# A change to a kernel

A Trainium2 kernel in Tile. Each change is traced through the code before it is run; then its result is given, and at the end why.

## The inputs

From the reference program:

~~~python
D_MODEL = 1024
BATCH = 1
SEQ = 512
DEPTH = 1
GRID_W = 64
CTX_LEN = 256
LRU_WIDTH = 512
LRU_BLOCKS = 8
LRU_BLOCK_W = LRU_WIDTH // LRU_BLOCKS
LRU_C = 8.0
CONV_W = 4
CONV_PAD_LO = 1
ATT_HEADS = 4
HEAD_DIM = 64
V_DIM = 2 * HEAD_DIM
QK_WIDTH = ATT_HEADS * 2 * HEAD_DIM
ATT_WIDTH = ATT_HEADS * V_DIM
MIX_WIDTH = LRU_WIDTH + ATT_WIDTH
IN_WIDTH = 2 * LRU_WIDTH + 2 * QK_WIDTH + ATT_WIDTH
ROPE_AXIS_DIM = HEAD_DIM // 2
ROPE_PAIRS = ROPE_AXIS_DIM // 2
ROPE_BASE = 10000.0
Q_BLOCK = 128
N_EXPERTS = 16
EC_FACTOR = 2
D_EXPERT = 2816
N_MOD = 6
EPS = 1e-6
kernel_name = "hybrid_rglru_diffattn_ecmoe_dit"
~~~

The reference program's inputs, by name, type and shape:

~~~text
x: float32 [1, 512, 1024]
c: float32 [1, 1024]
ctx: float32 [1, 256, 1024]
c_ctx: float32 [1024]
w_ada: float32 [1, 1024, 6144]
b_ada: float32 [1, 6144]
norm1_g: float32 [1, 1024]
norm2_g: float32 [1, 1024]
w_in: float32 [1, 1024, 2560]
conv_w: float32 [1, 4, 512]
conv_b: float32 [1, 512]
lru_wa: float32 [1, 2, 8, 64, 64]
lru_ba: float32 [1, 2, 8, 64]
lru_wi: float32 [1, 2, 8, 64, 64]
lru_bi: float32 [1, 2, 8, 64]
lru_lambda: float32 [1, 2, 512]
q_norm_g: float32 [1, 64]
k_norm_g: float32 [1, 64]
lambda_q1: float32 [1, 64]
lambda_k1: float32 [1, 64]
lambda_q2: float32 [1, 64]
lambda_k2: float32 [1, 64]
subln_g: float32 [1, 128]
w_out: float32 [1, 1024, 1024]
w_router: float32 [1, 1024, 16]
w_gate: float32 [1, 16, 1024, 2816]
w_up: float32 [1, 16, 1024, 2816]
w_down: float32 [1, 16, 2816, 1024]
~~~

## The kernel

This version passes the check below. Parts that the changes do not touch are left out, as marked.

~~~python
import math
from contextlib import ExitStack
import numpy as np
import concourse.bass as bass
import concourse.tile as tile
from concourse import mybir
from concourse._compat import with_exitstack
F32 = mybir.dt.float32
F32R = mybir.dt.float32r
I32 = mybir.dt.int32
AF = mybir.ActivationFunctionType
OP = mybir.AluOpType
AX = mybir.AxisListType
PSUM = bass.MemoryType.PSUM
D = 1024
S = 512
L = 256
T = S + L
KT = D // 128
LW = 512
NH = 4
NE = 16
CAP = 64
FE = 2816
NF = FE // 128
EPS = 1e-6
LAM0 = 0.8 - 0.6 * math.exp(-0.3 * 0)
RNG1 = 4
RNG2 = 3
RNG3 = 4
def bcast_rows(ap, n):
    return bass.AP(tensor=ap.tensor, offset=ap.offset, ap=[[0, n]] + [list(x) for x in ap.ap])
class Flow:
    SETS = {"Sigmoid": "sig", "Tanh": "sig", "Exp": "exp", "Sqrt": "sqrt", "Silu": "silu",
            "Gelu_apprx_tanh": "gelu"}
    def __init__(self, tc, nc):
# ... lines 37 to 47 left out
        self.boost = 0.0
    def proxy(self, e):
        flow = self
        class Proxy:
            def __getattr__(self, m):
                return lambda *a, **k: flow.add(e, m, a, k)
        return Proxy()
    @staticmethod
    def region(ap):
        (ps, pn), free = ap.ap[0], ap.ap[1:]
        p0, off = (ap.offset // ps, ap.offset % ps) if ps else (0, ap.offset)
# ... lines 59 to 72 left out
    def add(self, e, m, a, k, alt=()):
        AP = bass.AP
# ... lines 75 to 94 left out
    def copy(self, o, i):
        self.add("act", "activation", (o, i, AF.Copy), {}, [("vec", "tensor_copy", (o, i), {})])
    def tt(self, o, a, b, op):
        self.add("vec", "tensor_tensor", (o, a, b), {"op": op}, [("gp", "tensor_tensor", (o, a, b), {"op": op})])
# ... lines 99 to 135 left out
    def link(self, a, b, issue=False):
        if a is b or b["i"] in a["to"]:
            return
        if a["end"] is None:
            a["to"][b["i"]] = (b, issue)
            b["n"] += 1
        else:
            b["rt"] = max(b["rt"], self.after(a, b, issue))
    @staticmethod
    def after(a, b, issue):
        return a["st"] if issue else a["end"] + (0.06 if a["e"] == b["e"] else 0.2)
# ... lines 147 to 179 left out
    def flush(self):
# ... lines 181 to 193 left out
        for op in reversed(topo):
            c = min(v[3] for v in op["alt"].values())
            if op["e"] in ("sp", "aq"):
                c += 2.5 + op["bytes"] / 360e3
            op["lvl"] = op["boost"] + max([c, 0.0] + [s["lvl"] + (0.0 if issue else c)
                                                      for s, issue in op["to"].values()])
        ready = {e: [] for e in self.eng}
        def enter(o):
            for e in o["alt"]:
                ready[e].append(o)
# ... lines 204 to 206 left out
        order, left = [], len(ops)
        while left:
            best = None
            for e, lst in ready.items():
                if not lst:
                    continue
                f = self.free[e]
                m = None
                for o in lst:
                    st = max(f, o["rt"])
                    if e == "act" and o["set"] and o["set"] != self.act_set:
                        st += 1.3
                    key = (st if st > f + 0.05 else f, o["i"] if e in ("sp", "aq") else -o["lvl"])
                    if m is None or key < m[0]:
                        m = (key, o, st)
# ... lines 222 to 229 left out
            o["st"] = st
            if e in ("sp", "aq"):
                self.free[e] = st + o["cost"]
                beg = max(st + 1.5, self.dma_free)
                self.dma_free = beg + o["bytes"] / 360e3
                o["end"] = self.dma_free + 1.0
            else:
                o["end"] = self.free[e] = st + o["cost"]
                if e == "act" and o["set"]:
                    self.act_set = o["set"]
            order.append(o)
            for s, issue in o["to"].values():
                s["n"] -= 1
                s["rt"] = max(s["rt"], self.after(o, s, issue))
                if s["n"] == 0:
                    enter(s)
        with self.tc.manual_schedule():
            for o in order:
                getattr(self.eng[o["e"]], o["m"])(*o["a"], **o["k"])
        return order
@with_exitstack
def hybrid_block_kernel(ctx: ExitStack, tc: tile.TileContext, x, c, cx, c_ctx, w_ada, b_ada, norm1_g,
                        norm2_g, w_in, conv_w, conv_b, lru_wa, lru_ba, lru_wi, lru_bi, lru_lambda,
                        q_norm_g, k_norm_g, lambda_q1, lambda_k1, lambda_q2, lambda_k2, subln_g, w_out,
                        w_router, w_gate, w_up, w_down, rope, out):
    nc = tc.nc
    flow = Flow(tc, nc)
    act, vec, gp, pe, sp, aq = (flow.proxy(e) for e in ("act", "vec", "gp", "pe", "sp", "aq"))
    copy, tt = flow.copy, flow.tt
    def pool(name, bufs=1, **k):
        return tc.alloc_tile_pool(name=name, bufs=bufs, reuse_waits="tile", **k)
    P0 = pool("P0")
    P = pool("P")
    R1 = pool("R1")
    X = pool("X", side="right")
    M1 = pool("M1", side="right")
    A = pool("A")
    psA = pool("psA", space=PSUM)
    def ring1(shape, dt=F32):
        return R1.tile(shape, dt, name="ring1", tag="ring1", bufs=RNG1)
    def raw():
        return X.tile([128, D], F32, name="raw", tag="raw", bufs=4)
    def w4(shape):
        return M1.tile(shape, F32R, name="w4", tag="w4", bufs=6)
    def split(h, l, src):
        copy(h, src)
        tt(l, src, h.bitcast(F32), OP.subtract)
    pr = P.tile([128, 128], F32)
    rows = 0
    for src in (c, c_ctx, norm1_g, norm2_g, conv_w, conv_b, lru_ba, lru_bi, lru_lambda):
        n = int(np.prod(src.shape)) // 128
        aq.dma_start(pr[rows:rows + n, :], bass.AP(tensor=src.tensor, offset=src.offset, ap=[[128, n], [1, 128]]))
        rows += n
    xt = A.tile([128, 6, D], F32)
    for i in range(6):
        sp.dma_start(xt[:, i], x[i * 128:(i + 1) * 128] if i < 4 else cx[(i - 4) * 128:(i - 3) * 128])
    ij = P.tile([128, 128], I32)
    gp.iota(ij, pattern=[[1, 128]], base=0, channel_multiplier=-1)
    ident = P0.tile([128, 128], F32)
    vec.tensor_scalar(ident, ij, 0.0, None, op0=OP.is_equal)
    identr = P.tile([128, 128], F32R)
    vec.tensor_copy(identr, ident)
    half = P0.tile([128, 8], F32)
    vec.memset(half, -0.5)
    brow = P0.tile([128, 3, 512], F32)
    gp.memset(brow, 0.0)
    for g in range(4):
        aq.dma_start(brow[32 * g:32 * g + 2], bass.AP(tensor=b_ada.tensor, offset=b_ada.offset + g * 512,
                                                       ap=[[0, 2], [2048, 3], [1, 512]]))
    pst = psA.tile([128, 512], F32, name="sm")
    pe.transpose(pst[:, :rows], pr[:rows], ident[:rows, :rows])
    col = P0.tile([128, 80], F32)
    vec.tensor_copy(col[:, :rows], pst[:, :rows])
    c_c, cc_c, g1_c, g2_c = (col[:, 8 * i:8 * i + 8] for i in range(4))
    cw_c, cb_c, ba_c, bi_c, lam_c = col[:, 32:48], col[:, 48:52], col[:, 52:60], col[:, 60:68], col[:, 68:76]
    cs = P.tile([128, KT, 32], F32)
    gp.memset(cs, 0.0)
    act.activation(cs[:, :, 0], c_c, AF.Silu)
    act.activation(cs[:, :, 1], cc_c, AF.Silu)
    def mod_mm(m, k, g, w):
        pe.matmul(m[32 * g:32 * g + 32, :], cs[:, k, :], w, start=(k == 0), stop=(k == KT - 1), skip_group_check=True)
    def mod_fin(r, m):
        vec.tensor_tensor(brow[:, r, :], m, brow[:, r, :], op=OP.add)
    def mod_cols(r, pt):
        for j in range(4):
            pe.transpose(pt[:, j * 128:(j + 1) * 128], brow[:, r, j * 128:(j + 1) * 128], ident)
        return pt.rearrange("p (j g s) -> p s g j", j=4, g=4)
    def load_w_in(col0, between=None):
        whs, wls = [], []
        for q in range(2):
            if q and between:
                between()
            wr = raw().rearrange("p (k n) -> p k n", k=4)
            sp.dma_start(wr, w_in[q * 512:(q + 1) * 512, col0:col0 + 256].rearrange("(k p) n -> p k n", p=128))
            wh, wl = w4([128, 4, 256]), w4([128, 4, 256])
            split(wh, wl, wr)
            whs += [wh[:, i] for i in range(4)]
            wls += [wl[:, i] for i in range(4)]
        return whs, wls
    ss1 = P.tile([128, 6], F32)
    rs1 = P.tile([128, 6], F32)
    def rstd(o, ssum, n, w):
        gp.tensor_scalar(ssum, ssum, 1.0 / n, EPS, op0=OP.mult, op1=OP.add)
        gp.tensor_tensor(o, ssum, half[:, :w], op=OP.pow)
    sqj = A.tile([128, D], F32)
    for i in range(6):
        act.activation(sqj, xt[:, i, :], AF.Square, accum_out=ss1[:, i:i + 1])
    for i in (0, 2, 4):
        rstd(rs1[:, i:i + 2], ss1[:, i:i + 2], D, 2)
    for i in range(6):
        vec.tensor_scalar(xt[:, i, :], xt[:, i, :], rs1[:, i:i + 1], None, op0=OP.mult)
    xnT = A.tile([128, KT, T], F32)
    for k in range(KT):
        pb = psA.tile([128, 1024], F32, name="xT", bufs=3)
        for i in range(6):
            pe.transpose(pb[:, i * 128:(i + 1) * 128], xt[:, i, k * 128:(k + 1) * 128], ident)
        copy(xnT[:, k, :], pb[:, :T])
    m0 = psA.tile([128, 512], F32, name="m0")
    def mod0(ks):
        for k in ks:
            ta = A.tile([128, 2048], F32, name="ada", bufs=4)
            sp.dma_start(ta, w_ada[k * 128:(k + 1) * 128, :2048])
            for g in range(4):
                mod_mm(m0, k, g, ta[:, g * 512:(g + 1) * 512])
    mod0(range(6))
    W0 = load_w_in(1536, lambda: mod0((6, 7)))
    mod_fin(0, m0)
    mc = mod_cols(0, psA.tile([128, 512], F32, name="sm"))
    A1 = P.tile([128, 2, KT], F32)
    B1 = P.tile([128, 2, KT], F32)
    for s in range(2):
        vec.tensor_copy(B1[:, s].rearrange("p (g j) -> p g j", g=2), mc[:, s, 0:2])
        vec.scalar_tensor_tensor(A1[:, s].rearrange("p (g j) -> p g j", g=2), mc[:, s, 2:4], 1.0,
                                 g1_c.rearrange("p (g j) -> p g j", g=2), op0=OP.add, op1=OP.mult)
    hH, hL = [], []
    for i in range(2):
        h_, l_ = ring1([128, 4, T], F32R), ring1([128, 4, T], F32R)
        for k in range(4 * i, 4 * i + 4):
            flow.boost = 100.0 - k
            hH.append(h_[:, k % 4])
            hL.append(l_[:, k % 4])
            for s, sl in ((0, slice(0, S)), (1, slice(S, T))):
                act.activation(hH[k][:, sl], xnT[:, k, sl], AF.Identity, bias=B1[:, s, k:k + 1],
                               scale=A1[:, s, k:k + 1])
                vec.tensor_scalar(xnT[:, k, sl], xnT[:, k, sl], A1[:, s, k:k + 1], B1[:, s, k:k + 1],
                                  op0=OP.mult, op1=OP.add)
            tt(hL[k], xnT[:, k, :], hH[k].bitcast(F32), OP.subtract)
    flow.boost = 0.0
    flow.flush()
    psA.release()
    A.release()
    pb = pool("pb", space=PSUM)
    QK = pool("QK")
    LR = pool("LR")
    AT = pool("AT")
    def ac():
        return pb.tile([128, 512], F32, name="ac", tag="ac", bufs=3)
    def tr(dt=F32):
        return pb.tile([128, 512], dt, name="tr", tag="tr", bufs=1)
    def p3():
        return pb.tile([128, 3, 512], F32, name="p3", tag="p3", bufs=1).rearrange("p a n -> p (a n)")
    def pv_():
        return pb.tile([128, 512], F32, name="pv", tag="pv", bufs=1)
    def mm3(o, lh, ll, rh, rl, first, last):
        pe.matmul(o, lh, rh, start=first, stop=False, skip_group_check=True)
        pe.matmul(o, lh, rl, start=False, stop=False, skip_group_check=True)
        pe.matmul(o, ll, rh, start=False, stop=last, skip_group_check=True)
    def chan_chunk(w, with_ctx):
        wh, wl = w
        banks = [ac() for _ in range(3 if with_ctx else 2)]
        for q in range(2):
            ks = range(4 * q, 4 * q + 4)
            for j in range(2):
                ch = slice(j * 128, (j + 1) * 128)
                for k in ks:
                    mm3(banks[j], wh[k][:, ch], wl[k][:, ch], hH[k][:, :S], hL[k][:, :S], k == 0, k == KT - 1)
            if with_ctx:
                for j in range(2):
                    ch = slice(j * 128, (j + 1) * 128)
                    for k in ks:
                        mm3(banks[2][:, j * L:(j + 1) * L], wh[k][:, ch], wl[k][:, ch], hH[k][:, S:], hL[k][:, S:],
                            k == 0 and j == 0, k == KT - 1)
        return banks
    def tok_chunk(w, with_ctx, kouter=False):
        wh, wl = w
        n = 6 if with_ctx else 4
        banks = [ac() for _ in range(n // 2)]
        order = [(k, t) for k in range(KT) for t in range(n)] if kouter else \
            [(k, t) for q in range(2) for t in range(n) for k in range(4 * q, 4 * q + 4)]
        for k, t in order:
            ts = slice(t * 128, (t + 1) * 128)
            mm3(banks[t // 2][:, (t % 2) * 256:(t % 2 + 1) * 256], hH[k][:, ts], hL[k][:, ts], wh[k], wl[k],
                k == 0 and t % 2 == 0, k == KT - 1)
        return banks
    lru = M1.tile([128, 4, S], F32)
    att = M1.tile([128, 4, S], F32)
    A2 = P0.tile([128, KT], F32)
    B2 = P0.tile([128, KT], F32)
    mods = {}
    def mod_loads(r, k0, k1):
        if k0 == 0:
            mods[r] = pv_()
        flow.boost = 300.0
        for k in range(k0, k1):
            for i in range(2):
                ta = raw()
                sp.dma_start(ta, w_ada[k * 128:(k + 1) * 128, r * 2048 + i * 1024:r * 2048 + (i + 1) * 1024])
                for j in range(2):
                    mod_mm(mods[r], k, 2 * i + j, ta[:, j * 512:(j + 1) * 512])
        if k1 == KT:
            mod_fin(r, mods[r])
        flow.boost = 0.0
    W1 = load_w_in(1024)
    mod_loads(1, 0, 3)
    rp = QK.tile([128, 2, 4, 64], F32)
    sp.dma_start(rp, rope.rearrange("a (t p) d -> p a t d", p=128))
    gq = QK.tile([128, 2, 64], F32)
    gk = QK.tile([128, 2, 64], F32)
    for g_t, src in ((gq, q_norm_g), (gk, k_norm_g)):
        sp.dma_start(g_t[:, 0, :], bcast_rows(src, 128))
    lrow = AT.tile([1, 4, 64], F32)
    for i, src in enumerate((lambda_q1, lambda_k1, lambda_q2, lambda_k2)):
        sp.dma_start(lrow[:, i, :], bcast_rows(src, 1))
    sgr = AT.tile([128, 128], F32)
    sp.dma_start(sgr, bcast_rows(subln_g, 128))
    vec.tensor_scalar(gq[:, 0], gq[:, 0], 0.125, None, op0=OP.mult)
    tabs = []
    for g_t, nm in ((gq, "tq"), (gk, "tk")):
        for h in range(2):
            vec.tensor_copy(g_t[:, 1].rearrange("p (a h j) -> p a h j", a=2, h=2)[:, :, h],
                            g_t[:, 0].rearrange("p (a h j) -> p a h j", a=2, h=2)[:, :, 1 - h])
        tb = QK.tile([128, 2, 4, 64], F32, name=nm) if nm == "tq" else rp
        for a in range(2):
            vec.tensor_tensor(tb[:, a], rp[:, a], g_t[:, a][:, None, :].to_broadcast([128, 4, 64]), op=OP.mult)
        tabs.append(tb)
    tq, tk = tabs
    lsc = AT.tile([1, 64 + 4], F32)
    for i in range(2):
        vec.scalar_tensor_tensor(lsc[:, :64], lrow[:, 2 * i], 1.0, lrow[:, 2 * i + 1], op0=OP.mult, op1=OP.mult,
                                 accum_out=lsc[:, 64 + i:65 + i])
    act.activation(lsc[:, 64:66], lsc[:, 64:66], AF.Exp)
    vec.tensor_tensor(lsc[:, 66:67], lsc[:, 65:66], lsc[:, 64:65], op=OP.subtract)
    vec.tensor_scalar(lsc[:, 67:68], lsc[:, 66:67], -LAM0, None, op0=OP.add)
    nlam = AT.tile([128, 1], F32)
    gp.partition_broadcast(nlam, lsc[:, 67:68])
    vec.tensor_scalar(sgr, sgr, 1.0 - LAM0, None, op0=OP.mult)
    spc = LR.tile([128, 6, 8], F32)
    t0, t1, t2, t3, n8, p8 = (spc[:, i] for i in range(6))
    vec.tensor_scalar(t0, lam_c, -1.0, None, op0=OP.mult)
    vec.tensor_tensor(t1, t0, lam_c, op=OP.min)
    act.activation(t1, t1, AF.Exp)
    vec.tensor_scalar(t2, t1, 2.0, None, op0=OP.add)
    vec.reciprocal(t2, t2)
    vec.tensor_tensor(t1, t1, t2, op=OP.mult)
    vec.tensor_tensor(t2, t1, t1, op=OP.mult)
    vec.tensor_scalar(t3, t2, 1.0 / 17, 1.0 / 15, op0=OP.mult, op1=OP.add)
    for m in (13, 11, 9, 7, 5, 3, 1):
        vec.tensor_tensor(t3, t3, t2, op=OP.mult)
        vec.tensor_scalar(t3, t3, 1.0 / m, None, op0=OP.add)
    vec.tensor_tensor(t3, t3, t1, op=OP.mult)
    vec.tensor_scalar(t0, t0, 0.0, None, op0=OP.max)
    vec.scalar_tensor_tensor(t0, t3, 2.0, t0, op0=OP.mult, op1=OP.add)
    vec.tensor_scalar(n8, t0, -8.0, None, op0=OP.mult)
    vec.tensor_scalar(p8, t0, 8.0, None, op0=OP.mult)
    def load_bd(ct):
        bd = LR.tile([128, 2, 2, 128], F32, name="bd", bufs=2)
        gp.memset(bd, 0.0)
        for gi, src in ((0, lru_wa), (1, lru_wi)):
            for s in range(2):
                sp.dma_start(bd[s * 64:(s + 1) * 64, :, gi, s * 64:(s + 1) * 64],
                             src[:, 2 * ct + s].rearrange("d w v -> w d v"))
        return bd
    def lru_conv(hf, banks):
        res = []
        for j in range(2):
            ct = 2 * hf + j
            xc = LR.tile([128, T], F32, name="xc", bufs=2)
            w = [cw_c[:, 4 * i + ct:4 * i + ct + 1] for i in range(4)]
            for o, n, src in ((0, S, banks[j]), (S, L, banks[2][:, j * L:(j + 1) * L])):
                d = xc[:, o:o + n]
                vec.tensor_scalar(d, src, w[1], cb_c[:, ct:ct + 1], op0=OP.mult, op1=OP.add)
                for i, lo, hi in ((0, 1, n), (2, 0, n - 1), (3, 0, n - 2)):
                    vec.scalar_tensor_tensor(d[:, lo:hi], src[:, lo + i - 1:hi + i - 1], w[i], d[:, lo:hi],
                                             op0=OP.mult, op1=OP.add)
            res.append(xc)
        return res
    def lru_dir(ct, d, xc, bd):
        pg = p3()
        gt = []
        for gi, bc, cuts in ((0, ba_c, ((0, S), (S, T))), (1, bi_c, ((0, L), (L, T)))):
            for a, b in cuts:
                pe.matmul(pg[:, gi * T + a:gi * T + b], bd[:, d, gi, :], xc[:, a:b], start=True, stop=True)
            g_t = LR.tile([128, T], F32, name=f"g{gi}")
            act.activation(g_t, pg[:, gi * T:(gi + 1) * T], AF.Sigmoid, bias=bc[:, 4 * d + ct:4 * d + ct + 1])
            gt.append(g_t)
        r, u = gt
        th = LR.tile([128, T], F32, name="th")
        i8 = 4 * d + ct
        act.activation(th, r, AF.Tanh, scale=p8[:, i8:i8 + 1])
        act.activation(r, r, AF.Exp, scale=n8[:, i8:i8 + 1])
        tt(u, u, xc, OP.mult)
        tm = LR.tile([128, T], F32, name="tm")
        tt(tm, r, r, OP.mult)
        vec.scalar_tensor_tensor(th, tm, 1.0, th, op0=OP.add, op1=OP.mult)
        act.activation(th, th, AF.Sqrt)
        first = S if d == 0 else T - 1
        vec.memset(th[:, first:first + 1], 1.0)
        tt(u, u, th, OP.mult)
        if d == 0:
            vec.tensor_tensor_scan(th[:, S:], r[:, S:], u[:, S:], 0.0, op0=OP.mult, op1=OP.add)
            vec.tensor_tensor_scan(lru[:, ct, :], r[:, :S], u[:, :S], th[:, T - 1:T], op0=OP.mult, op1=OP.add)
        else:
            vec.tensor_tensor_scan(th[:, ::-1], r[:, ::-1], u[:, ::-1], 0.0, op0=OP.mult, op1=OP.add)
            tt(lru[:, ct], lru[:, ct], th[:, :S], OP.add)
    def qk_post(v, t, tb, kind, dst):
        sq = QK.tile([128, 512], F32, name="sq", bufs=2)
        act.activation(sq, v, AF.Square)
        sst = QK.tile([128, 2, 8], F32, name="sst", bufs=2)
        vec.tensor_reduce(sst[:, 0], sq.rearrange("p (g e) -> p g e", e=64), axis=AX.X, op=OP.add)
        rstd(sst[:, 1], sst[:, 0], 64, 8)
        xn = QK.tile([128, 512], F32, name="xn")
        vec.tensor_tensor(xn.rearrange("p (g e) -> p g e", e=64), v.rearrange("p (g e) -> p g e", e=64),
                          sst[:, 1][:, :, None].to_broadcast([128, 8, 64]), op=OP.mult)
        o = QK.tile([128, 512], F32, name="ro") if kind != "q" else None
        o4 = dst[:, t:t + 2].rearrange("p t (g e) -> p t g e", g=4) if kind == "q" else \
            o.rearrange("p (t g e) -> p t g e", t=2, g=4)
        if kind == "ctx":
            tt(o.rearrange("p (g e) -> p g e", e=64), xn.rearrange("p (g e) -> p g e", e=64),
               gk[:, 0][:, None, :].to_broadcast([128, 8, 64]), OP.mult)
        else:
            vec.tensor_tensor(o4, xn.rearrange("p (t g e) -> p t g e", t=2, g=4),
                              tb[:, 0, t:t + 2][:, :, None, :].to_broadcast([128, 2, 4, 64]), op=OP.mult)
            sw = QK.tile([128, 512], F32, name="sq", bufs=2)
            x6 = xn.rearrange("p (t g a h j) -> p t g a h j", t=2, g=4, a=2, h=2)
            o6 = sw.rearrange("p (t g a h j) -> p t g a h j", t=2, g=4, a=2, h=2)
            tb6 = tb[:, 1, t:t + 2].rearrange("p t (a h j) -> p t a h j", a=2, h=2)
            for h in range(2):
                for i in range(2):
# ... lines 568 to 573 left out
        hl = QK.tile([128, 8, 2, 64], F32R, name="hl", tag="hl", bufs=2)
# ... lines 575 to 580 left out
    def k_chunk(hf, w):
        kS = AT.tile([128, 4, T], F32R, name="kS")
        b = tok_chunk(w, True, kouter=(hf == 0))
        for i in range(3):
            qk_post(b[i], 2 * i, tk, "k" if i < 2 else "ctx", kS)
        return kS
    def q_chunk(hf, w):
        qT = AT.tile([128, 4, 256], F32, name="qT")
        b = tok_chunk(w, False)
        for i in range(2):
            qk_post(b[i], 2 * i, tq, "q", qT)
        return qT
    def v_chunk(hf, w):
        V = AT.tile([128, 6, 256], F32, name="V")
        b = tok_chunk(w, True)
        for i in range(3):
            copy(V[:, 2 * i:2 * i + 2].rearrange("p t n -> p (t n)"), b[i])
        return V
    def g_chunk(hf, w):
        b = chan_chunk(w, False)
        for j in range(2):
            ge = QK.tile([128, 512], F32, name="ge", bufs=1)
            act.activation(ge, b[j], AF.Gelu_apprx_tanh)
            tt(lru[:, 2 * hf + j], lru[:, 2 * hf + j], ge, OP.mult)
    def att_half(hf, kS, V, qT):
        def q_tile(t):
            hl = QK.tile([128, 4, 3, 64], F32R, name="hl", tag="hl", bufs=2)
# ... lines 608 to 612 left out
            for b in range(2):
                qs = AT.tile([128, 4, 128], F32R, name=f"qs{b}", bufs=2)
# ... lines 615 to 620 left out
        def scores(qs, h):
            p = p3()
            sums = AT.tile([128, 8], F32, name="sums", bufs=3)
# ... lines 624 to 628 left out
            for cc in range(2):
                pss = p[:, cc * T:(cc + 1) * T]
                vec.tensor_reduce(sums[:, cc:cc + 1], pss, axis=AX.X, op=OP.max, negate=True)
                e = AT.tile([128, T], F32, name=f"e{cc}", bufs=2 - cc)
# ... lines 633 to 635 left out
        def weigh(es, sums, h, r0):
            vec.reciprocal(sums[:, 4:6], sums[:, 2:4])
            vec.scalar_tensor_tensor(sums[:, 6:7], sums[:, 2:3], nlam, sums[:, 5:6], op0=OP.mult, op1=OP.mult)
            gp.tensor_copy(r0[:, h:h + 1], sums[:, 4:5])
            vec.scalar_tensor_tensor(es[0], es[1], sums[:, 6:7], es[0], op0=OP.mult, op1=OP.add)
            wT = AT.tile([128, T], F32, name="wT", bufs=2)
            for k0, n in ((0, 4), (4, 2)):
                pw = tr()
                for kt in range(n):
                    pe.transpose(pw[:, kt * 128:(kt + 1) * 128], es[0][:, (k0 + kt) * 128:(k0 + kt + 1) * 128], ident)
                copy(wT[:, k0 * 128:(k0 + n) * 128], pw[:, :n * 128])
            return wT
        def values(wT, h, pv, ssa):
            hs = slice(h * 128, (h + 1) * 128)
            for kt in range(6):
                pe.matmul(pv[:, hs], wT[:, kt * 128:(kt + 1) * 128], V[:, kt, hs], start=(kt == 0), stop=(kt == 5))
            sq = AT.tile([128, 128], F32, name="sqa", bufs=1)
            act.activation(sq, pv[:, hs], AF.Square, accum_out=ssa[:, h:h + 1])
        def finish(t, pv, ssa, r0):
# ... lines 655 to 657 left out
            rs = AT.tile([128, 2], F32, name="rs", bufs=2)
            rstd(rs, ssa, 128, 2)
            vec.tensor_tensor(rs, rs, r0, op=OP.mult)
            at = AT.tile([128, 256], F32, name="at", bufs=1)
# ... lines 662 to 670 left out
        for i in range(8 + 2):
            if i < 8:
                t, h = divmod(i, 2)
                if h == 0:
                    st[t] = (AT.tile([128, 2], F32, name="r0", bufs=2), AT.tile([128, 2], F32, name="ssa", bufs=2))
# ... lines 676 to 694 left out
    qT = q_chunk(0, W1)
    bd = load_bd(0)
    bd2 = load_bd(1)
    W3 = load_w_in(0)
    mod_loads(2, 0, 4)
    V = v_chunk(0, W2)
# ... lines 701 to 705 left out
    for _ in range(2):
        next(at0)
    for ct, bd_ in ((0, bd), (1, bd2)):
        for d in range(2):
            lru_dir(ct, d, xc[ct], bd_)
            next(at0)
    W5 = load_w_in(1536 + 256)
    b = chan_chunk(W4, True)
    xc = lru_conv(1, b)
    bd = load_bd(2)
    bd2 = load_bd(3)
    for ct, bd_ in ((2, bd), (3, bd2)):
        for d in range(2):
            lru_dir(ct, d, xc[ct - 2], bd_)
            next(at0)
    for r in (1, 2):
        mc = mod_cols(r, tr())
        if r == 1:
            vec.tensor_copy(B2.rearrange("p (g j) -> p g j", g=2), mc[:, 0, 2:4])
        else:
            vec.scalar_tensor_tensor(A2.rearrange("p (g j) -> p g j", g=2), mc[:, 0, 0:2], 1.0,
                                     g2_c.rearrange("p (g j) -> p g j", g=2), op0=OP.add, op1=OP.mult)
    kS = k_chunk(1, W5)
    qT = q_chunk(1, load_w_in(1024 + 256))
    V = v_chunk(1, load_w_in(2048 + 256))
# ... lines 731 to 734 left out
    woH, woL = [], []
    for k in range(KT):
        if k in (0, 3):
            wh3, wl3 = ring1([128, 3, D], F32R), ring1([128, 3, D], F32R)
        wh, wl = (wh3[:, k % 3], wl3[:, k % 3]) if k < 6 else (w4([128, D]), w4([128, D]))
        wr = raw()
        sp.dma_start(wr, w_out[k * 128:(k + 1) * 128, :])
        split(wh, wl, wr)
        woH.append(wh)
        woL.append(wl)
    flow.flush()
    AT.release()
    LR.release()
    QK.release()
    pb.release()
    R2 = pool("R2")
    RT = pool("RT", side="right")
    pd = pool("pd", space=PSUM)
    aux = R2.tile([128, 4, NE + 1], F32)
    gp.iota(aux[:, :, NE], pattern=[[128, 4]], base=0, channel_multiplier=1, allow_small_or_imprecise_dtypes=True)
    slots = R2.tile([128, CAP], F32)
    gp.iota(slots, pattern=[[1, CAP]], base=0, channel_multiplier=0, allow_small_or_imprecise_dtypes=True)
    slT = R2.tile([128, 4, NE], F32)
    af = R2.tile([16, S], F32)
    m2row = RT.tile([128, D], F32)
    for i in range(2):
        gp.partition_broadcast(m2row[:, i * 512:(i + 1) * 512], brow[32 * i:32 * i + 1, 1, :])
    X1s = {}
    def load_x1(t):
        X1s[t] = RT.tile([128, D], F32, name="X1", bufs=2)
        sp.dma_start(X1s[t], x[t * 128:(t + 1) * 128])
    wrt = RT.tile([128, KT, NE], F32)
    XN = [raw() for _ in range(4)]
    def out_proj(t):
        ts = slice(t * 128, (t + 1) * 128)
        mh = RT.tile([128, KT, 128], F32R, name="mh", bufs=2)
        ml = RT.tile([128, KT, 128], F32R, name="ml", bufs=2)
# ... lines 772 to 774 left out
        po = pd.tile([128, D], F32, name="po", bufs=2)
        s2 = RT.tile([128, 8], F32, name="s2", bufs=2)
        for q in range(2):
            c2 = slice(q * 512, (q + 1) * 512)
            for k in range(KT):
                mm3(po[:, c2], mh[:, k], ml[:, k], woH[k][:, c2], woL[k][:, c2], k == 0, k == KT - 1)
            tm = RT.tile([128, 512], F32, name="tm", bufs=2)
            vec.tensor_tensor(tm, po[:, c2], m2row[:, c2], op=OP.mult)
            tt(X1[:, c2], X1[:, c2], tm, OP.add)
            sq = RT.tile([128, 512], F32, name="sq", bufs=1)
            act.activation(sq, X1[:, c2], AF.Square, accum_out=s2[:, q:q + 1])
        sp.dma_start(out[ts, :], X1)
        return s2
    def route(t, s2):
        ts = slice(t * 128, (t + 1) * 128)
        vec.tensor_tensor(s2[:, 2:3], s2[:, 0:1], s2[:, 1:2], op=OP.add)
        rstd(s2[:, 3:4], s2[:, 2:3], D, 1)
        act.activation(XN[t][:, :512], X1s[t][:, :512], AF.Copy, scale=s2[:, 3:4])
        vec.tensor_scalar(XN[t][:, 512:], X1s[t][:, 512:], s2[:, 3:4], None, op0=OP.mult)
        hT = RT.tile([128, KT, 128], F32, name="h2T", bufs=1)
        pt = pd.tile([128, D], F32, name="pt", bufs=1)
        for k in range(KT):
            pe.transpose(pt[:, k * 128:(k + 1) * 128], XN[t][:, k * 128:(k + 1) * 128], ident)
        for k in range(KT):
            if k % 2:
                act.activation(hT[:, k], pt[:, k * 128:(k + 1) * 128], AF.Identity, bias=B2[:, k:k + 1],
                               scale=A2[:, k:k + 1])
            else:
                vec.tensor_scalar(hT[:, k], pt[:, k * 128:(k + 1) * 128], A2[:, k:k + 1], B2[:, k:k + 1],
                                  op0=OP.mult, op1=OP.add)
        pl = pd.tile([128, 512], F32, name="pl", bufs=1)
        for k in range(KT):
            pe.matmul(pl[:, :NE], hT[:, k], wrt[:, k], start=(k == 0), stop=(k == KT - 1))
        vec.tensor_reduce(s2[:, 4:5], pl[:, :NE], axis=AX.X, op=OP.max, negate=True)
        act.activation(aux[:, t, :NE], pl[:, :NE], AF.Exp, bias=s2[:, 4:5], scale=1.0, accum_out=s2[:, 5:6])
        vec.reciprocal(s2[:, 6:7], s2[:, 5:6])
        vec.tensor_scalar(aux[:, t, :NE], aux[:, t, :NE], s2[:, 6:7], None, op0=OP.mult)
        pT = pd.tile([128, 512], F32, name="pT", bufs=1)
        pe.transpose(pT[:16, :128], aux[:, t, :NE], ident)
        vec.tensor_copy(af[:, ts], pT[:16, :128])
    for t in range(2):
        load_x1(t)
    sp.dma_start(wrt, w_router.rearrange("(k p) e -> p k e", p=128))
    prev = None
    for t in range(4):
# ... lines 820 to 831 left out
    E = pool("E", side="right")
# ... lines 833 to 835 left out
    def slot():
        i = cnt[0] % nring
        cnt[0] += 1
        if i < RNG2:
            return R2.tile([128, 3, D], F32, name="r2", bufs=RNG2)
        if i < RNG2 + RNG1:
            return ring1([128, 3, D])
        return R3.tile([128, 3, D], F32, name="r3", bufs=RNG3)
    def etr(shape, dt=F32):
        return pe_ps.tile(shape, dt, name="tr", tag="tr", bufs=1)
    m8 = E.tile([16, 8], F32)
    pos = E.tile([16, S], F32)
# ... lines 848 to 850 left out
    ones = E.tile([16, S], F32)
    vec.memset(ones, 1.0)
    vec.tensor_scalar(af, af, -1.0, None, op0=OP.is_equal)
    vec.tensor_tensor_scan(pos, ones, af, 0.0, op0=OP.mult, op1=OP.add)
    vec.tensor_tensor(pos, pos, af, op=OP.mult)
# ... lines 856 to 860 left out
    m5row = E.tile([128, D], F32)
    for i in range(2):
        gp.partition_broadcast(m5row[:, i * 512:(i + 1) * 512], brow[64 + 32 * i:65 + 32 * i, 2, :])
    def load_gu(e):
        res = []
        for k in range(KT):
            pair = []
            for w in (w_gate, w_up):
                s = slot().rearrange("p a d -> p (a d)")[:, :FE]
                sp.dma_start(s, w[e, k * 128:(k + 1) * 128, :])
                pair.append(s)
            res.append(pair)
        return res
    def load_dn(e):
        res = []
        for j in range(0, NF, 3):
            n = min(3, NF - j)
            s = slot()
            sp.dma_start(s[:, :n], w_down[e, j * 128:(j + n) * 128, :].rearrange("(a p) d -> p a d", p=128))
            for a in range(n):
                res.append(s[:, a])
        return res
    def gather(pair):
        xe = E.tile([128, KT, 128], F32, name="xe", bufs=2)
        oh = E.tile([128, 4, 2, CAP], F32, name="oh", bufs=2)
# ... lines 886 to 888 left out
        for kk in range(2):
            pg = etr([128, 4, 128])
            for k4 in range(4):
                k = 4 * kk + k4
                for t in range(4):
                    pe.matmul(pg[:, k4], XN[t][:, k * 128:(k + 1) * 128], oh[:, t].rearrange("p i s -> p (i s)"),
                              start=(t == 0), stop=(t == 3))
            for k4 in range(4):
                k = 4 * kk + k4
                act.activation(xe[:, k], pg[:, k4], AF.Identity, bias=B2[:, k:k + 1], scale=A2[:, k:k + 1])
        gis = []
        for i in range(2):
            pi = etr([128, NE + 1])
            for t in range(4):
                for hh in range(2):
                    pe.matmul(pi[hh * 64:(hh + 1) * 64], oh[:, t, i], aux[:, t], start=(t == 0), stop=(t == 3),
                              skip_group_check=True)
            g_t = E.tile([128, 1], F32, name="gate", bufs=4)
            ix = E.tile([64, 1], I32, name="ix", bufs=4)
            vec.tensor_copy(g_t, pi[:, 2 * pair + i:2 * pair + i + 1])
            vec.tensor_copy(ix, pi[:64, NE:NE + 1])
            gis.append((g_t, ix))
        return xe, gis
    FC = [(f, min(512, FE - f)) for f in range(0, FE, 512)]
    def up_part(xe, i, wgu):
        gu = [pe_ps.tile([128, 512], F32, name="gu", tag="gu", bufs=6) for _ in FC]
        es = slice(i * CAP, (i + 1) * CAP)
        for k in range(KT):
            for (f, n), b in zip(FC, gu):
                for hh in range(2):
                    pe.matmul(b[hh * 64:(hh + 1) * 64, :n], xe[:, k, es], wgu[k][hh][:, f:f + n],
                              start=(k == 0), stop=(k == KT - 1), skip_group_check=True)
        return gu
    def down_part(gu, wd, g_t, ix):
        hT = E.tile([128, NF, CAP], F32, name="hT", bufs=2)
        y = pe_ps.tile([128, 512], F32, name="y", tag="y", bufs=1)
        for (f, n), b in zip(FC, gu):
            sg = E.tile([128, 512], F32, name="sg", bufs=2)
            act.activation(sg[64:128, :n], b[:64, :n], AF.Silu)
            vec.tensor_tensor(sg[64:128, :n], sg[64:128, :n], b[64:128, :n], op=OP.mult)
            pt = etr([128, 4, CAP])
            for j in range(n // 128):
                pe.transpose(pt[:, j], sg[64:128, j * 128:(j + 1) * 128], ident[64:128, 64:128])
            act.activation(hT[:, f // 128:f // 128 + n // 128], pt[:, :n // 128], AF.Copy)
        for ff in range(NF):
            for hh in range(2):
                pe.matmul(y[hh * 64:(hh + 1) * 64, :], hT[:, ff], wd[ff][:, hh * 512:(hh + 1) * 512],
                          start=(ff == 0), stop=(ff == NF - 1), skip_group_check=True)
        ys = E.tile([64, D], F32, name="ys", bufs=2)
        for hh in range(2):
            pp = slice(hh * 64, (hh + 1) * 64)
            cs_ = slice(hh * 512, (hh + 1) * 512)
            vec.scalar_tensor_tensor(ys[:, cs_], y[pp, :], g_t[pp, :], m5row[pp, cs_], op0=OP.mult, op1=OP.mult)
        gp.indirect_dma_start(out=out, out_offset=bass.IndirectOffsetOnAxis(ap=ix[:, :1], axis=0), in_=ys,
                              in_offset=None, compute_op=OP.add)
    xg = gather(0)
    flow.flush()
    act, vec, gp, pe, sp = nc.scalar, nc.vector, nc.gpsimd, nc.tensor, nc.sync
    for e in range(NE):
        wgu = load_gu(e)
        wd = load_dn(e)
        cur = xg
        gu = up_part(cur[0], e % 2, wgu)
        if e % 2 == 1 and e + 1 < NE:
            xg = gather((e + 1) // 2)
        down_part(gu, wd, *cur[1][e % 2])
    for p_ in (pe_ps, E, R3, R2, R1, P, P0, X):
        p_.release()
_INS = ["x", "c", "ctx", "c_ctx", "w_ada", "b_ada", "norm1_g", "norm2_g", "w_in", "conv_w", "conv_b",
        "lru_wa", "lru_ba", "lru_wi", "lru_bi", "lru_lambda", "q_norm_g", "k_norm_g", "lambda_q1", "lambda_k1",
        "lambda_q2", "lambda_k2", "subln_g", "w_out", "w_router", "w_gate", "w_up", "w_down"]
def _rope_table():
    n, grid, pairs = S, 64, 16
    inv = (np.float32(10000.0) ** (-np.arange(pairs, dtype=np.float32) / np.float32(pairs))).astype(np.float32)
    t = np.arange(n)
    tab = np.zeros((2, n, 2, 2, pairs), np.float32)
    for a, p in ((0, t // grid), (1, t % grid)):
        ang = p.astype(np.float32)[:, None] * inv
        tab[0, :, a, 0] = tab[0, :, a, 1] = np.cos(ang)
        tab[1, :, a, 0] = -np.sin(ang)
        tab[1, :, a, 1] = np.sin(ang)
    return tab.reshape(2, n, 64)
def kernel(**inputs):
    import concourse.bacc as bacc
    from concourse.bass_utils import run_bass_kernel_spmd
    nc = bacc.Bacc("TRN2", target_bir_lowering=False, num_devices=1)
    arrays, args = {}, []
    for name in _INS + ["rope"]:
        a = _rope_table() if name == "rope" else np.ascontiguousarray(inputs[name])
        arrays[f"in_{name}_dram"] = a
        ap = nc.dram_tensor(f"in_{name}_dram", a.shape, mybir.dt.from_np(a.dtype), kind="ExternalInput").ap()
        if len(a.shape) > 1 and a.shape[0] == 1:
            ap = ap[0]
        args.append(ap)
    o = nc.dram_tensor("out_0_dram", (1, S, D), mybir.dt.float32, kind="ExternalOutput").ap()
    args.append(o[0])
    with tile.TileContext(nc) as tc:
        hybrid_block_kernel(tc, *args)
    r = run_bass_kernel_spmd(nc, [arrays], core_ids=[0])
    return r.results[0]["out_0_dram"]
~~~

## The check

Each version is built for the chip and then run in the instruction-level simulator with its race detector on. The run must end, and the outputs must be finite and agree with the reference within bounds. A version can fail by a data race, a semaphore race, a deadlock, NaN or inf, wrong values, a read of memory that it has not written, or a refusal by the build. The simulator fills memory that was never written with NaN and refuses most reads of bytes that still belong to an earlier tile. Tile gives a tile its slot at its first write; tiles of one tag take their slots in the order in which the code first writes them, while other ready work may be reordered; a deadlock over slots is found when the kernel is built. The race detector takes semaphore waits and drains, with what follows from them, as order. Queue order serves between TensorE's matmuls and transposes, except in the row-tile case below; on another engine it does not order a compute instruction's write after an earlier compute instruction's read, whatever the distance. It also counts as data races, when nothing orders them, two engines on one PSUM bank and 32-partition quadrant, reads included; two matmuls from different row tiles of one tiling mode into one bank and quadrant; and two Pool instructions in which different Q7 cores both read or both write the same 16 partitions, the cores being counted from each operand's start partition. A wait on an engine's compute instruction covers its earlier compute instructions. Most reads of SBUF or PSUM bytes last written under another tensor's name are refused, padding included.

## Change 1, to the kernel above

~~~diff
--- before.py
+++ after.py
@@ -248,13 +248,11 @@
                 getattr(self.eng[o["e"]], o["m"])(*o["a"], **o["k"])
         return order
 @with_exitstack
-def hybrid_block_kernel(ctx: ExitStack, tc: tile.TileContext, x, c, cx, c_ctx, w_ada, b_ada, norm1_g,
-                        norm2_g, w_in, conv_w, conv_b, lru_wa, lru_ba, lru_wi, lru_bi, lru_lambda,
-                        q_norm_g, k_norm_g, lambda_q1, lambda_k1, lambda_q2, lambda_k2, subln_g, w_out,
-                        w_router, w_gate, w_up, w_down, rope, out):
+def hybrid_block_kernel(ctx: ExitStack, tc: tile.TileContext, x, cx, w_ada, b_ada, w_in, w_out, w_router, w_gate,
+                        w_up, w_down, cols, gains, lams, lru_w, rope, out):
     nc = tc.nc
     flow = Flow(tc, nc)
-    act, vec, gp, pe, sp, aq = (flow.proxy(e) for e in ("act", "vec", "gp", "pe", "sp", "aq"))
+    act, vec, gp, pe, sp = (flow.proxy(e) for e in ("act", "vec", "gp", "pe", "sp"))
     copy, tt = flow.copy, flow.tt
     def pool(name, bufs=1, **k):
         return tc.alloc_tile_pool(name=name, bufs=bufs, reuse_waits="tile", **k)
@@ -263,6 +261,7 @@
     R1 = pool("R1")
     X = pool("X", side="right")
     M1 = pool("M1", side="right")
+    TB = pool("TB")
     A = pool("A")
     psA = pool("psA", space=PSUM)
     def ring1(shape, dt=F32):
@@ -275,11 +274,8 @@
         copy(h, src)
         tt(l, src, h.bitcast(F32), OP.subtract)
     pr = P.tile([128, 128], F32)
-    rows = 0
-    for src in (c, c_ctx, norm1_g, norm2_g, conv_w, conv_b, lru_ba, lru_bi, lru_lambda):
-        n = int(np.prod(src.shape)) // 128
-        aq.dma_start(pr[rows:rows + n, :], bass.AP(tensor=src.tensor, offset=src.offset, ap=[[128, n], [1, 128]]))
-        rows += n
+    rows = cols.shape[0]
+    sp.dma_start(pr[:rows, :], cols)
     xt = A.tile([128, 6, D], F32)
     for i in range(6):
         sp.dma_start(xt[:, i], x[i * 128:(i + 1) * 128] if i < 4 else cx[(i - 4) * 128:(i - 3) * 128])
@@ -294,7 +290,7 @@
     brow = P0.tile([128, 3, 512], F32)
     gp.memset(brow, 0.0)
     for g in range(4):
-        aq.dma_start(brow[32 * g:32 * g + 2], bass.AP(tensor=b_ada.tensor, offset=b_ada.offset + g * 512,
+        sp.dma_start(brow[32 * g:32 * g + 2], bass.AP(tensor=b_ada.tensor, offset=b_ada.offset + g * 512,
                                                        ap=[[0, 2], [2048, 3], [1, 512]]))
     pst = psA.tile([128, 512], F32, name="sm")
     pe.transpose(pst[:, :rows], pr[:rows], ident[:rows, :rows])
@@ -328,17 +324,18 @@
         return whs, wls
     ss1 = P.tile([128, 6], F32)
     rs1 = P.tile([128, 6], F32)
+    ada = [A.tile([128, 2048], F32, name=f"ada{i}") for i in range(4)]
+    xnT = A.tile([128, KT, T], F32)
+    sqj = xnT.rearrange("p k t -> p (k t)")[:, :D]
     def rstd(o, ssum, n, w):
         gp.tensor_scalar(ssum, ssum, 1.0 / n, EPS, op0=OP.mult, op1=OP.add)
         gp.tensor_tensor(o, ssum, half[:, :w], op=OP.pow)
-    sqj = A.tile([128, D], F32)
     for i in range(6):
         act.activation(sqj, xt[:, i, :], AF.Square, accum_out=ss1[:, i:i + 1])
     for i in (0, 2, 4):
         rstd(rs1[:, i:i + 2], ss1[:, i:i + 2], D, 2)
     for i in range(6):
         vec.tensor_scalar(xt[:, i, :], xt[:, i, :], rs1[:, i:i + 1], None, op0=OP.mult)
-    xnT = A.tile([128, KT, T], F32)
     for k in range(KT):
         pb = psA.tile([128, 1024], F32, name="xT", bufs=3)
         for i in range(6):
@@ -347,7 +344,7 @@
     m0 = psA.tile([128, 512], F32, name="m0")
     def mod0(ks):
         for k in ks:
-            ta = A.tile([128, 2048], F32, name="ada", bufs=4)
+            ta = ada[k % 4]
             sp.dma_start(ta, w_ada[k * 128:(k + 1) * 128, :2048])
             for g in range(4):
                 mod_mm(m0, k, g, ta[:, g * 512:(g + 1) * 512])
@@ -441,39 +438,38 @@
         flow.boost = 0.0
     W1 = load_w_in(1024)
     mod_loads(1, 0, 3)
-    rp = QK.tile([128, 2, 4, 64], F32)
+    rp = TB.tile([128, 2, 4, 64], F32)
     sp.dma_start(rp, rope.rearrange("a (t p) d -> p a t d", p=128))
-    gq = QK.tile([128, 2, 64], F32)
-    gk = QK.tile([128, 2, 64], F32)
-    for g_t, src in ((gq, q_norm_g), (gk, k_norm_g)):
-        sp.dma_start(g_t[:, 0, :], bcast_rows(src, 128))
-    lrow = AT.tile([1, 4, 64], F32)
-    for i, src in enumerate((lambda_q1, lambda_k1, lambda_q2, lambda_k2)):
-        sp.dma_start(lrow[:, i, :], bcast_rows(src, 1))
-    sgr = AT.tile([128, 128], F32)
-    sp.dma_start(sgr, bcast_rows(subln_g, 128))
-    vec.tensor_scalar(gq[:, 0], gq[:, 0], 0.125, None, op0=OP.mult)
+    gn = TB.tile([128, 256], F32)
+    sp.dma_start(gn, bcast_rows(gains, 128))
+    lrow = TB.tile([1, 4, 64], F32)
+    sp.dma_start(lrow.rearrange("p a d -> p (a d)"), bcast_rows(lams, 1))
+    gq = TB.tile([128, 2, 64], F32)
+    gk = TB.tile([128, 2, 64], F32)
+    sgr = gn[:, 128:]
+    vec.tensor_copy(gk[:, 0], gn[:, 64:128])
+    vec.tensor_scalar(gq[:, 0], gn[:, :64], 0.125, None, op0=OP.mult)
     tabs = []
     for g_t, nm in ((gq, "tq"), (gk, "tk")):
         for h in range(2):
             vec.tensor_copy(g_t[:, 1].rearrange("p (a h j) -> p a h j", a=2, h=2)[:, :, h],
                             g_t[:, 0].rearrange("p (a h j) -> p a h j", a=2, h=2)[:, :, 1 - h])
-        tb = QK.tile([128, 2, 4, 64], F32, name=nm) if nm == "tq" else rp
+        tb = TB.tile([128, 2, 4, 64], F32, name=nm) if nm == "tq" else rp
         for a in range(2):
             vec.tensor_tensor(tb[:, a], rp[:, a], g_t[:, a][:, None, :].to_broadcast([128, 4, 64]), op=OP.mult)
         tabs.append(tb)
     tq, tk = tabs
-    lsc = AT.tile([1, 64 + 4], F32)
+    lsc = TB.tile([1, 64 + 4], F32)
     for i in range(2):
         vec.scalar_tensor_tensor(lsc[:, :64], lrow[:, 2 * i], 1.0, lrow[:, 2 * i + 1], op0=OP.mult, op1=OP.mult,
                                  accum_out=lsc[:, 64 + i:65 + i])
     act.activation(lsc[:, 64:66], lsc[:, 64:66], AF.Exp)
     vec.tensor_tensor(lsc[:, 66:67], lsc[:, 65:66], lsc[:, 64:65], op=OP.subtract)
     vec.tensor_scalar(lsc[:, 67:68], lsc[:, 66:67], -LAM0, None, op0=OP.add)
-    nlam = AT.tile([128, 1], F32)
+    nlam = TB.tile([128, 1], F32)
     gp.partition_broadcast(nlam, lsc[:, 67:68])
     vec.tensor_scalar(sgr, sgr, 1.0 - LAM0, None, op0=OP.mult)
-    spc = LR.tile([128, 6, 8], F32)
+    spc = TB.tile([128, 6, 8], F32)
     t0, t1, t2, t3, n8, p8 = (spc[:, i] for i in range(6))
     vec.tensor_scalar(t0, lam_c, -1.0, None, op0=OP.mult)
     vec.tensor_tensor(t1, t0, lam_c, op=OP.min)
@@ -492,12 +488,10 @@
     vec.tensor_scalar(n8, t0, -8.0, None, op0=OP.mult)
     vec.tensor_scalar(p8, t0, 8.0, None, op0=OP.mult)
     def load_bd(ct):
-        bd = LR.tile([128, 2, 2, 128], F32, name="bd", bufs=2)
+        bd = TB.tile([128, 2, 2, 128], F32, name="bd", bufs=2)
         gp.memset(bd, 0.0)
-        for gi, src in ((0, lru_wa), (1, lru_wi)):
-            for s in range(2):
-                sp.dma_start(bd[s * 64:(s + 1) * 64, :, gi, s * 64:(s + 1) * 64],
-                             src[:, 2 * ct + s].rearrange("d w v -> w d v"))
+        for s in range(2):
+            sp.dma_start(bd[s * 64:(s + 1) * 64, :, :, s * 64:(s + 1) * 64], lru_w[ct, s])
         return bd
     def lru_conv(hf, banks):
         res = []
@@ -746,6 +740,7 @@
     AT.release()
     LR.release()
     QK.release()
+    TB.release()
     pb.release()
     R2 = pool("R2")
     RT = pool("RT", side="right")
@@ -954,9 +949,17 @@
         down_part(gu, wd, *cur[1][e % 2])
     for p_ in (pe_ps, E, R3, R2, R1, P, P0, X):
         p_.release()
-_INS = ["x", "c", "ctx", "c_ctx", "w_ada", "b_ada", "norm1_g", "norm2_g", "w_in", "conv_w", "conv_b",
-        "lru_wa", "lru_ba", "lru_wi", "lru_bi", "lru_lambda", "q_norm_g", "k_norm_g", "lambda_q1", "lambda_k1",
-        "lambda_q2", "lambda_k2", "subln_g", "w_out", "w_router", "w_gate", "w_up", "w_down"]
+_INS = ["x", "ctx", "w_ada", "b_ada", "w_in", "w_out", "w_router", "w_gate", "w_up", "w_down"]
+_COLS = ["c", "c_ctx", "norm1_g", "norm2_g", "conv_w", "conv_b", "lru_ba", "lru_bi", "lru_lambda"]
+def _layout(inputs):
+    r = {n: np.ascontiguousarray(inputs[n]) for n in _INS}
+    r["cols"] = np.concatenate([inputs[n].reshape(-1, 128) for n in _COLS])
+    r["gains"] = np.concatenate([inputs[n].reshape(-1) for n in ("q_norm_g", "k_norm_g", "subln_g")])
+    r["lams"] = np.concatenate([inputs[n].reshape(-1) for n in ("lambda_q1", "lambda_k1", "lambda_q2", "lambda_k2")])
+    w = np.stack([inputs["lru_wa"].reshape(2, 4, 2, 64, 64), inputs["lru_wi"].reshape(2, 4, 2, 64, 64)])
+    r["lru_w"] = np.ascontiguousarray(w.transpose(2, 3, 4, 1, 0, 5))
+    r["rope"] = _rope_table()
+    return r
 def _rope_table():
     n, grid, pairs = S, 64, 16
     inv = (np.float32(10000.0) ** (-np.arange(pairs, dtype=np.float32) / np.float32(pairs))).astype(np.float32)
@@ -973,8 +976,7 @@
     from concourse.bass_utils import run_bass_kernel_spmd
     nc = bacc.Bacc("TRN2", target_bir_lowering=False, num_devices=1)
     arrays, args = {}, []
-    for name in _INS + ["rope"]:
-        a = _rope_table() if name == "rope" else np.ascontiguousarray(inputs[name])
+    for name, a in _layout(inputs).items():
         arrays[f"in_{name}_dram"] = a
         ap = nc.dram_tensor(f"in_{name}_dram", a.shape, mybir.dt.from_np(a.dtype), kind="ExternalInput").ap()
         if len(a.shape) > 1 and a.shape[0] == 1:
~~~

### Trace

1. The hunks, in order.
- Signature: the small inputs become `cols, gains, lams, lru_w`; the `aq` proxy goes.
- New SBUF pool `TB`, allocated between `M1` and `A`, on the default side.
- `pr`: nine `aq` DMAs become one `sp` DMA of `cols`.
- `brow` loads move from `aq` to `sp`.
- Four single tiles `ada0..ada3`; `xnT` is declared earlier; `sqj` becomes a view of the first 1024 columns of `xnT`.
- `mod0` uses `ada[k % 4]` in place of a tag with `bufs=4`.
- `rp, gq, gk, lrow, tq, lsc, nlam, spc` move from QK/AT/LR to TB; new tile `gn`; `sgr` is a view `gn[:, 128:]`.
- `bd` moves to TB; four DMAs become two from `lru_w[ct, s]`.
- `TB.release()` after `QK.release()`.
- Host: `_layout` builds the packed arrays.

2. Argument order. `_layout` inserts x, ctx, w_ada, b_ada, w_in, w_out, w_router, w_gate, w_up, w_down, then cols, gains, lams, lru_w, rope. The signature reads `x, cx, w_ada, b_ada, w_in, w_out, w_router, w_gate, w_up, w_down, cols, gains, lams, lru_w, rope, out`. They match one for one. Does `ap = ap[0]` strip a packed array? cols has 76 rows, lru_w leads with 4, rope with 2, gains and lams are 1-D. None is stripped.

3. `cols`. Rows of 128: c 8, c_ctx 8, norm1_g 8, norm2_g 8, conv_w 16, conv_b 4, lru_ba 8, lru_bi 8, lru_lambda 8. The total is 76, which agrees with `lam_c = col[:, 68:76]` and fits `col` of 80 columns. `_COLS` keeps the order of the old loop, and `reshape(-1, 128)` gives the same flat rows as the old `[[128, n], [1, 128]]`. The transpose reads `pr[:rows]`, all written by the one DMA.

4. `brow` on `sp`. The pattern is unchanged: 2 partitions at 0, 32, 64, 96, after `gp.memset(brow, 0.0)`. The DMA overwrites memset bytes of the same tile, a tracked write after write. No cast is involved, so the SP queue is legal. Of the data they touch, the four DMAs wait only for a memset that depends on nothing, so these data waits cannot be part of a cycle.

5. `sqj` inside `xnT`. Flat columns 0..1023 cover `xnT[:, 0, 0:768]` and `xnT[:, 1, 0:256]`. The six `act.activation(sqj, xt[:, i, :], AF.Square, accum_out=...)` write there. Can a Square land after `copy(xnT[:, k, :], pb[:, :T])` for k = 0 or 1? Each copy reads `pb`, which six transposes fill from all six `xt[:, i]`. Each `xt[:, i]` was scaled by `rs1[:, i:i + 1]`, which comes through `rstd` from `ss1`, the accumulator output of those Squares. So every copy lies behind all six Squares through a chain of reads after writes, in the emitted order as well as in semaphores. The bytes carry the same tensor name, and nothing reads `sqj`. The copies then rewrite all 768 columns of rows 0 and 1.

6. `ada[k % 4]`. Trips: k=0→ada0, 1→ada1, 2→ada2, 3→ada3, 4→ada0, 5→ada1, then `mod0((6, 7))` →ada2, ada3. The DMA of k=4 overwrites ada0, which four `mod_mm(m0, 0, g, ...)` read. Before, a new tile took a freed slot; now it is a write after read on one tile. Two things matter. The first is the emitted order, which Flow decides; the lines that build its edges (`add`, `touch`, `region`) are left out. The printed key orders SP ops by `o["i"]` among equal start times, and ada4 has a later index than the six `xt` loads and ada0..3. The second is the semaphore: given that order, Tile records the write after read on the tile and makes the DMA wait for the matmuls. Those matmuls need `cs` and ada0 only, both fed by earlier SP entries (`pr`, ada0), so the wait cannot close a cycle. The printed lines show no fault; the edge itself rests on unseen code.

7. SBUF space in the first phase. A held xt 24 KiB, sqj 4, xnT 24, ada 4×8=32: 84 KiB. Now it holds 80 KiB. TB per partition: rp 2048 B, tq 2048, gn 1024, lrow 1024, gq 512, gk 512, lsc 272, nlam 4, spc 192, bd 2×2048 = 11,732 B before padding. Net growth is about 7.5 KiB. Other live pools: R1 4×12288 = 48 KiB; X 4×4 = 16; M1 w4 6×4 = 24 plus lru and att 16 = 40; P0 brow 6 + ident 0.5 + col and small ≈ 7; P pr, ij, identr 1.5 + cs 1 + small ≈ 2.8. Sum: 48+16+40+7+2.8+80+11.5 ≈ 205.3 KiB. The Trainium skill, "SBUF — State Buffer", gives about 208 KiB usable, so bytes are needed. R1 49,152; X 16,384; M1 40,960; A 81,920; TB 11,732; P0 512+32+6144+320+32+32 = 7,072; P 512×3+1024+24+24+64+64 = 2,736. Total 209,956 against about 212,800, leaving about 2,800 B for padding of the small tiles, some fifteen of them. It fits on the printed tiles; tiles in omitted lines could add to these pools. The second phase holds the same tiles as before, only in another pool.

8. Release order. The default side stacks P0, P, R1, TB, A; A goes, then QK, LR, AT come. Releases run AT, LR, QK, TB: last in, first out. Later uses of TB tiles: `brow`, `A2`, `B2`, `ident`, `half` live in P0, so routing and experts touch nothing in TB.

9. `gn`. `bcast_rows(gains, 128)` gives `[[0,128],[1,256]]` into `[128, 256]`. Columns 0:64 are q_norm_g, 64:128 k_norm_g, 128:256 subln_g (128 wide, as the old `sgr`). `gq[:, 0]` is written by the scale from `gn[:, :64]`, `gk[:, 0]` by the copy, both before the swap loop reads them. `sgr` is scaled in place once on disjoint columns. `tq` is computed from `rp` before `rp` is overwritten as `tk`, as the loop order shows. `lrow` receives 256 values in the order q1, k1, q2, k2, matching `lrow[:, 2 * i]` and `lrow[:, 2 * i + 1]`.

10. `lru_w`. The stack has axes (gi, d, ct, s, w, v); block index 2·ct+s matches `reshape(2, 4, 2, 64, 64)`. `transpose(2, 3, 4, 1, 0, 5)` yields (ct, s, w, d, gi, v). `lru_w[ct, s]` is [64, 2, 2, 64] = (w, d, gi, v), and the destination `bd[s*64:(s+1)*64, :, :, s*64:(s+1)*64]` is (partition, d, gi, v), read as `bd[:, d, gi, :]`. The destination's d step 256 and gi step 128 form four runs of 64 in one partition. Off-diagonal blocks come from the memset. Slots: bd(0), bd(1) are consumed by the first `lru_dir` loop before `load_bd(2)`, `load_bd(3)` are written.

11. Weighing. Index maps, release order and the `sqj` alias close on printed lines. The first-phase space is close but under the limit. The riskiest new access is the reload `sp.dma_start(ta, ...)` into `ada[k % 4]`; it is a tracked write after the `mod_mm` reads of the same tile, and no printed line breaks that order. The forecast is a pass, with a refusal for space as the next most likely outcome.

Verdict before the run: it passes the check (chance of passing: 77 in 100).

### Result

The version was refused by the build.

~~~text
ValueError: Not enough space for pool "AT" with 46.78125 kb per partition, max_allocated=0 in MemoryType.SB. There was 46.625 kb per partition left
  Pool allocated at kernel.py:258
  line 988, in kernel: hybrid_block_kernel(tc, *args)
  line 951, in hybrid_block_kernel: p_.release()
~~~

## Trying a fix

The pool `AT` asks for 46.78125 KiB, 47,904 bytes, and 46.625 KiB, 47,744 bytes, were left: 160 short. Its printed tiles, each padded to 32 bytes, add up to exactly 47,904. The tables now lie in `TB`, which stays under `QK`, `LR` and `AT`, so moving them frees nothing in the second phase. One item is new there. `gn` takes 1,024 bytes where `sgr` alone took 512, while `gq` and `gk` still take 512 each: the raw q and k gains stand twice. Without those 512 bytes `AT` would fit by 352. A repair has to supply at least 160 bytes while these pools are live. Letting `gq` and `gk` be columns of `gn`, with their swapped halves appended, removes the duplicate and keeps the packed DMA.

~~~diff
--- before.py
+++ after.py
@@ -441,21 +441,20 @@
     rp = TB.tile([128, 2, 4, 64], F32)
     sp.dma_start(rp, rope.rearrange("a (t p) d -> p a t d", p=128))
-    gn = TB.tile([128, 256], F32)
-    sp.dma_start(gn, bcast_rows(gains, 128))
+    gn = TB.tile([128, 384], F32)
+    sp.dma_start(gn[:, :256], bcast_rows(gains, 128))
     lrow = TB.tile([1, 4, 64], F32)
     sp.dma_start(lrow.rearrange("p a d -> p (a d)"), bcast_rows(lams, 1))
-    gq = TB.tile([128, 2, 64], F32)
-    gk = TB.tile([128, 2, 64], F32)
-    sgr = gn[:, 128:]
-    vec.tensor_copy(gk[:, 0], gn[:, 64:128])
-    vec.tensor_scalar(gq[:, 0], gn[:, :64], 0.125, None, op0=OP.mult)
+    gq = (gn[:, :64], gn[:, 256:320])
+    gk = (gn[:, 64:128], gn[:, 320:384])
+    sgr = gn[:, 128:256]
+    vec.tensor_scalar(gq[0], gq[0], 0.125, None, op0=OP.mult)
     tabs = []
     for g_t, nm in ((gq, "tq"), (gk, "tk")):
         for h in range(2):
-            vec.tensor_copy(g_t[:, 1].rearrange("p (a h j) -> p a h j", a=2, h=2)[:, :, h],
-                            g_t[:, 0].rearrange("p (a h j) -> p a h j", a=2, h=2)[:, :, 1 - h])
+            vec.tensor_copy(g_t[1].rearrange("p (a h j) -> p a h j", a=2, h=2)[:, :, h],
+                            g_t[0].rearrange("p (a h j) -> p a h j", a=2, h=2)[:, :, 1 - h])
         tb = TB.tile([128, 2, 4, 64], F32, name=nm) if nm == "tq" else rp
         for a in range(2):
-            vec.tensor_tensor(tb[:, a], rp[:, a], g_t[:, a][:, None, :].to_broadcast([128, 4, 64]), op=OP.mult)
+            vec.tensor_tensor(tb[:, a], rp[:, a], g_t[a][:, None, :].to_broadcast([128, 4, 64]), op=OP.mult)
         tabs.append(tb)
     tq, tk = tabs
@@ -550,5 +549,5 @@
         if kind == "ctx":
             tt(o.rearrange("p (g e) -> p g e", e=64), xn.rearrange("p (g e) -> p g e", e=64),
-               gk[:, 0][:, None, :].to_broadcast([128, 8, 64]), OP.mult)
+               gk[0][:, None, :].to_broadcast([128, 8, 64]), OP.mult)
         else:
             vec.tensor_tensor(o4, xn.rearrange("p (t g e) -> p t g e", t=2, g=4),
~~~

`gn`, `gq` and `gk` shrink from 2,048 bytes to 1,536, so `AT` should find 47.125 KiB for its 46.78125, with 352 bytes spare. The scale and the swaps touch disjoint columns or read what was written before, and the k gains stay intact for the context keys. Later pools come after `TB.release()`. What remains is whatever the refusal hid: the reload of `ada`, the `sqj` alias, or a left-out use of `gq` or `gk`. Chance of passing: 85 in 100.

The patched version passed the check.

The pass confirms the count: 512 bytes taken out of `TB` were enough for `AT`, and no later fault lay behind the refusal. One phrase of the try was loose: `gq[:, 0]` held the q gains scaled by 0.125, so only the k gains stood twice in raw form, though both staged halves of `gn` cost space. The patch cures the fault and gives up nothing of the change; the packed load stays. The `ada` reload and the `sqj` alias passed with it, in the simulator and not on a chip. Only 352 bytes remain. `lrow`, a one-partition tile, still takes 1,024 bytes on each partition and is another place to save.

## Why change 1 failed

Pools that are live together must fit one SBUF partition, of which the Trainium skill, "SBUF — State Buffer", gives about 208 KiB as usable. Before the change the 512 B `sgr` tile held only its own gain and the q and k gains were loaded straight into `gq` and `gk`. That left about 352 B spare with `AT` allocated.

On a chip. The build refuses this version, so no program exists and nothing reaches a chip.

The trace in hindsight. Step 7 went wrong in its last sentence: "The second phase holds the same tiles as before, only in another pool." This was assumed without a comparison, although step 1 had itself listed "new tile `gn`".

The byte count went to the first phase only. Its unpadded total of 209,956 B is right, 210,016 B with padding. The tighter phase was never added: QK, LR and AT take 84,896 B where A took 81,920 B. The printed tiles bring it to 212,992 B, no margin against the limit that step 7 itself used. The build found 160 B less room than this sum allows, a difference that the printed lines do not explain.

Step 11 says truly that "The first-phase space is close but under the limit", but it weighed no other phase, and so its forecast of a pass rested on the count of the roomier phase. The reload into `ada[k % 4]` that it called riskiest stands unchanged in the patched version, which passed.

To carry over. When tiles move into a longer-lived pool and small inputs are packed into one tile, compare old and new bytes tile by tile, and add up every phase in which the pool is live. A staging tile kept beside the tiles copied from it is growth, and it can overflow a phase that was nearly full.
